# A change to a kernel

A Trainium2 kernel in Tile for eight cores. Each change is traced through the code before it is run; then its result is given, and at the end why.

## The inputs

From the reference program:

~~~python
D_MODEL = 2048
BATCH = 1
SEQ = 256
DEPTH = 1
CHUNK = 64
Q_BLOCK = 128
MLA_HEADS = 8
MLA_Q_LORA = 512
MLA_KV_LORA = 256
MLA_NOPE = 128
MLA_ROPE = 64
MLA_V = 128
ROPE_THETA = 10000.0
FOX_HEADS = 8
FOX_HEAD_DIM = 128
D_FF = 4 * D_MODEL
EPS = 1e-6
OFF_CQ = 0
OFF_CKV = OFF_CQ + MLA_Q_LORA
OFF_KR = OFF_CKV + MLA_KV_LORA
OFF_FQ = OFF_KR + MLA_ROPE
OFF_FK = OFF_FQ + FOX_HEADS * FOX_HEAD_DIM
OFF_FV = OFF_FK + FOX_HEADS * FOX_HEAD_DIM
OFF_FF = OFF_FV + FOX_HEADS * FOX_HEAD_DIM
OFF_G = OFF_FF + FOX_HEADS
D_IN = OFF_G + 2 * D_MODEL
kernel_name = "hybrid_mla_fox_gated_block"
_drawn_inputs = setup_float32
def setup_float32(seed: int = 0) -> dict:
    key = jax.random.key(0)
    ks = jax.random.split(key, 20)
    f32 = jnp.float32
    def w(k, shape, fan_in):
        return jax.random.normal(k, shape, f32) * (fan_in ** -0.5)
    def gain(k, shape):
        return 1.0 + 0.02 * jax.random.normal(k, shape, f32)
    return {
        "x": jax.random.normal(ks[0], (BATCH, SEQ, D_MODEL), f32),
        "attn_norm": gain(ks[1], (DEPTH, D_MODEL)),
        "w_in": w(ks[2], (DEPTH, D_MODEL, D_IN), D_MODEL),
        "fox_f_bias": jax.random.uniform(ks[3], (DEPTH, FOX_HEADS), f32, 1.0, 6.0),
        "q_norm": gain(ks[4], (DEPTH, MLA_Q_LORA)),
        "w_uq": w(ks[5], (DEPTH, MLA_Q_LORA, MLA_HEADS * (MLA_NOPE + MLA_ROPE)), MLA_Q_LORA),
        "kv_norm": gain(ks[6], (DEPTH, MLA_KV_LORA)),
        "w_ukv": w(ks[7], (DEPTH, MLA_KV_LORA, MLA_HEADS * (MLA_NOPE + MLA_V)), MLA_KV_LORA),
        "w_mla_branch": w(ks[8], (DEPTH, MLA_HEADS * MLA_V, D_MODEL), MLA_HEADS * MLA_V),
        "w_fox_branch": w(ks[9], (DEPTH, FOX_HEADS * FOX_HEAD_DIM, D_MODEL), FOX_HEADS * FOX_HEAD_DIM),
        "w_out": w(ks[10], (DEPTH, D_MODEL, D_MODEL), D_MODEL),
        "mlp_norm": gain(ks[11], (DEPTH, D_MODEL)),
        "w_up": w(ks[12], (DEPTH, D_MODEL, D_FF), D_MODEL),
        "w_down": w(ks[13], (DEPTH, D_FF, D_MODEL), D_FF),
        "final_norm": gain(ks[14], (D_MODEL,)),
    }
def setup_float32(seed=0):
    import zlib
    import numpy as np
    out = dict(_drawn_inputs(seed))
    spreads = {}
    factors = {'attn_norm': 8.0, 'q_norm': 8.0, 'kv_norm': 8.0, 'mlp_norm': 9.471, 'final_norm': 7.739}
    for name, (base, spread) in spreads.items():
        noise = np.random.default_rng([zlib.crc32(name.encode()), seed]).standard_normal(out[name].shape)
        drawn = base * np.exp(spread * noise) if base else spread * noise
        out[name] = __import__('jax').numpy.asarray(drawn.astype(out[name].dtype))
    for name, factor in factors.items():
        out[name] = (out[name] * factor).astype(out[name].dtype)
    return out
def setup_inputs():
    return {k: jnp.asarray(v).astype(jnp.bfloat16) for k, v in setup_float32(0).items()}
~~~

## The kernel

This version passes the check below.

~~~python
import math
import numpy as np
import concourse.bass as bass
from concourse import mybir
from concourse.replica_groups import get_cc_xor_peer_info
BF = mybir.dt.bfloat16
HF = mybir.dt.float16
F32 = mybir.dt.float32
AF = mybir.ActivationFunctionType
OP = mybir.AluOpType
AX = mybir.AxisListType
P = 128
D = 2048
EPS = 1e-6
NEG = -1.0e30
CORES = ("core_a", "core_b", "hbm")
GROUPS = [list(range(8))]
LOGSET = "natural_log_exp_and_others"
SIGSET = "sigmoid_and_others"
def input_shard_spec():
    c = CORES
    return {
        "fox_f_bias": (None, c),
        "w_uq": (None, None, c),
        "w_ukv": (None, None, c),
        "w_mla_branch": (None, None, c),
        "w_fox_branch": (None, None, c),
        "w_out": (None, None, c),
        "mlp_norm": (None, c),
        "w_up": (None, None, c),
        "w_down": (None, c, None),
    }
def rope_table():
    pos = np.arange(256, dtype=np.float32)
    inv = 1.0 / (10000.0 ** (np.arange(0, 64, 2, dtype=np.float32) / 64))
    ang = inv[:, None] * pos[None, :]
    cos, sin = np.cos(ang), np.sin(ang)
    t = np.stack([cos, sin, -sin], axis=1)
    return t
def kernel(tc, ins, outs):
    nc = tc.nc
    sync_dep = mybir.DependencyInfo(mybir.DependencyClass.Sync, mybir.DependencyReason.DATA)
    chain = []
    def wload(out, in_, depth=4):
        d = nc.sync.dma_start(out=out, in_=in_)
        chain.append(d)
        if len(chain) > depth:
            tc.add_manual_dep(d.ins, chain[-1 - depth].ins.name, sync_dep, reason="load window")
        return d
    rope = nc.inline_tensor(rope_table().astype(np.float16), name="rope_table")
    eye8 = nc.inline_tensor(np.eye(8, dtype=np.float32), name="eye8")
    out_v = outs[0].rearrange("b (t p) d -> p (b t) d", p=P)
    x_v = ins["x"].rearrange("b (t p) d -> p (b t) d", p=P)
    win = ins["w_in"].rearrange("l (k p) n -> p (l k) n", p=P)
    def kview(name):
        return ins[name].rearrange("l (k p) n -> p (l k) n", p=P)
    with (
        tc.sbuf_pool(name="sb", bufs=1) as sb,
        tc.psum_pool(name="pa", bufs=4) as pa,
        tc.psum_pool(name="pt", bufs=2) as pt,
        tc.psum_pool(name="pq", bufs=2) as pq,
    ):
        def S(name, shape, dt=BF, tag=None):
            return sb.tile(shape, dt, name=name, tag=tag or name)
        def acc():
            return pa.tile([P, 512], F32, name="acc")
        def small():
            return pq.tile([P, 512], F32, name="small")
        wsrc = S("wsrc", [P, 512])
        nc.vector.memset(wsrc[:], 0.0)
        ident = S("ident", [P, P])
        nc.gpsimd.memset(ident[:], 0.0)
        nc.gpsimd.affine_select(out=ident[:], in_=ident[:], compare_op=OP.not_equal, fill=1.0,
                                base=0, pattern=[[-1, P]], channel_multiplier=1)
        epst = S("epst", [P, 1], F32)
        nc.gpsimd.memset(epst[:], EPS)
        gsta = S("gsta", [16, P])
        nc.scalar.dma_start(out=gsta[:], in_=ins["attn_norm"].rearrange("l (k p) -> (l k) p", p=P))
        nc.scalar.preload_act_table_set(LOGSET)
        pid = nc.sync.partition_id()
        pidp = nc.gpsimd.partition_id()
        pidv = nc.vector.partition_id()
        pida = nc.scalar.partition_id()
        xt = [S(f"xt{t}", [P, D]) for t in range(2)]
        for t in range(2):
            for i in range(2):
                sl = slice(1024 * i, 1024 * i + 1024)
                nc.sync.dma_start(out=xt[t][:, sl], in_=x_v[:, t, sl])
        def wslice(name, off, tag, after=None):
            w = S(name, [P, 16, P], tag=tag)
            for i in range(4):
                d = wload(w[:, 4 * i : 4 * i + 4, :], win[:, 4 * i : 4 * i + 4, bass.ds(off, 128)])
                if after is not None and i == 0:
                    tc.add_manual_dep(d.ins, after.ins.name, sync_dep, reason="exchange first")
            return w
        cs = S("cs", [P, 3, 256], HF)
        nc.sync.dma_start(out=cs[0:32], in_=rope[:])
        wc = wslice("wc", pid * 128 + ((pid + 1) >> 3) * 3008, "L0")
        gstb = S("gstb", [32, P])
        nc.vector.memset(gstb[:], 0.0)
        wg = [[S(f"wg{b}{i}", [P, 8, 256], tag=f"L{4 + 2 * b + i}") for i in range(2)] for b in range(2)]
        def load_gate(b, i0, i1, depth=4):
            for i in range(i0, i1):
                wload(wg[b][i // 2][:, 4 * (i % 2) : 4 * (i % 2) + 4, :], win[:, 4 * i : 4 * i + 4, bass.ds(pid * 256 + 3912 + 2048 * b, 256)], depth)
        for i, (nm, r0, n) in enumerate((("q_norm", 0, 4), ("kv_norm", 4, 2), ("mlp_norm", 6, 2))):
            nc.sync.dma_start(out=gstb[r0 : r0 + n, :], in_=ins[nm].rearrange("l (k p) -> (l k) p", p=P))
            if i < 2:
                load_gate(0, i, i + 1, 6)
        wuq = S("wuq", [P, 4, 192])
        wload(wuq[:], kview("w_uq"))
        wukv = S("wukv", [P, 2, 256])
        wload(wukv[:], kview("w_ukv"))
        def pslice(w, off, cuts, after=None):
            for a, b in zip(cuts, cuts[1:]):
                d = wload(w[:, a:b, :], win[:, bass.ds(8 * (pid & 1) + a, b - a), bass.ds((pid >> 1) * 256 + off, 256)])
                if after is not None and a == cuts[0]:
                    tc.add_manual_dep(d.ins, after.ins.name, sync_dep, reason="exchange first")
        wk, wq, wv = [S(nm, [P, 8, 256], tag=f"L{i}") for i, nm in ((1, "wk"), (2, "wq"), (3, "wv"))]
        pslice(wk, 1856, (0, 2))
        ones = S("ones", [P, P])
        nc.gpsimd.memset(ones[:], 1.0)
        U = S("U", [P, P])
        nc.gpsimd.memset(U[:], 1.0)
        nc.gpsimd.affine_select(out=U[:], in_=U[:], compare_op=OP.is_ge, fill=0.0,
                                base=0, pattern=[[1, P]], channel_multiplier=-1)
        Um = S("Um", [P, P])
        nc.gpsimd.memset(Um[:], 0.0)
        nc.gpsimd.affine_select(out=Um[:], in_=Um[:], compare_op=OP.is_ge, fill=-1.0,
                                base=0, pattern=[[1, P]], channel_multiplier=-1)
        mfox = S("mfox", [P, P])
        nc.gpsimd.memset(mfox[:], 0.0)
        nc.gpsimd.affine_select(out=mfox[:], in_=mfox[:], compare_op=OP.is_ge, fill=NEG,
                                base=0, pattern=[[-1, P]], channel_multiplier=1)
        mmla = S("mmla", [P, P])
        nc.gpsimd.memset(mmla[:], 0.0)
        nc.gpsimd.memset(mmla[0:64, 64:128], NEG)
        xc = S("xc", [P, 2, 256])
        for t in range(2):
            nc.gpsimd.tensor_copy(xc[:, t, :], xt[t][:, bass.ds(pidp * 256, 256)])
        def rsqrt_mean(out, in_, n, tmp):
            nc.scalar.activation(tmp, in_, AF.Ln, scale=1.0 / n, bias=epst[0 : in_.shape[0], 0:1])
            nc.scalar.activation(out, tmp, AF.Exp, scale=-0.5)
        cqa = S("cqa", [P, 2, 8, P], HF)
        oma = S("oma", [P, 8, 256])
        ofa = S("ofa", [P, 8, 256])
        ma = [[S(f"ma{t}{j}", [P, 8, P]) for j in range(2)] for t in range(2)]
        ha = [[S(f"ha{t}{j}", [P, 8, P]) for j in range(2)] for t in range(2)]
        ssa = [S(f"ssa{t}", [P, 8, 1], F32) for t in range(2)]
        pieces = [[(0, 64), (512, 64), (1024, 64), (1536, 64)], [(0, 64), (512, 64), (1024, 64), (1536, 32), (1792, 32)]]
        da = [[S(f"da{t}{j}", [P, 8, f]) for j, (_, f) in enumerate(pieces[t])] for t in range(2)]
        h3w = [S(f"h3w{t}", [P, 4 - t, 8, 66]) for t in range(2)]
        h3l = S("h3l", [P, 2, 8, 34])
        h3a = [[h3w[0][:, j] for j in range(4)], [h3w[1][:, j] for j in range(3)] + [h3l[:, j] for j in range(2)]]
        pkq = S("pkq", [P, 3, 256], HF)
        fss = S("fss", [P, 4], F32)
        nc.gpsimd.memset(fss[:, 0:1], EPS)
        h3s = [[S(f"h3{t}{j}", [P, f + 2]) for j, (_, f) in enumerate(pieces[t])] for t in range(2)]
        for t in range(2):
            for j, (_, f) in enumerate(pieces[t]):
                nc.gpsimd.memset(h3s[t][j][:, f + 1 : f + 2], 0.0)
        early = [[cqa], [pkq], [oma], [ofa], ssa] + [[m] for m in ma[0] + ma[1] + ha[0] + ha[1]]
        late = [[d] for d in da[0] + da[1]] + [h3a[0], h3a[1][0:3], h3a[1][3:5]]
        nc.gpsimd.tensor_copy(cs[32:64, 0:2, :], cs[0:32, 0:3:2, :])
        nc.gpsimd.tensor_copy(cs[64:96, 0:2, :], cs[0:32, 0:3:2, :])
        nc.gpsimd.tensor_copy(cs[96:128, 0:2, :], cs[0:32, 0:2, :])
        E = mybir.EngineType
        with tc.manual_schedule(engines={E.PE, E.DVE, E.Activation, E.Pool, E.SP}):
            slot = {}
            def opened(groups):
                return tc.collective(replica_groups=GROUPS, shared_outs=[s[:] for grp in groups for s in grp], sems=len(groups))
            def send(dst, src, **pattern):
                return cc.remote_dma_broadcast_einops(dst[:], src[:], remote_sem=slot[id(dst)], **pattern)
            def gather(*pairs):
                inc = sum(send(dst, src, repeat="R p f -> S p R f") for dst, src in pairs)
                cc.wait_inc(slot[id(pairs[0][0])], inc, acquire=[dst[:] for dst, _ in pairs])
            def to_pair(dst, src):
                for arm in tc.SwitchCoreId([E.Pool], n=512):
                    peer = get_cc_xor_peer_info(arm.logical, 1, node_id_4=arm.node_id_4)
                    cc.remote_dma(dst[:], src[:], remote_sem=slot[id(dst)], pid=peer.peer_pid, routing_id=peer.peer_routing_id, dma_engine_mask=peer.peer_dma_mask)
                cc.wait_inc(slot[id(dst)], 16, acquire=[dst[:]])
            with opened(early) as cc:
                slot.update((id(s), sem) for grp, sem in zip(early, cc.sems) for s in grp)
                def warm(n, w=512):
                    ps = small()
                    for _ in range(n):
                        nc.tensor.matmul(ps[:, 0:w], wsrc[:, 0:P], wsrc[:, 0:w], start=True, stop=True)
                g = S("g", [P, 24], F32)
                warm(5)
                ps = pt.tile([P, 16], BF, name="tp")
                nc.tensor.transpose(ps[:], gsta[:], ident[0:16, 0:16])
                nc.vector.tensor_copy(g[:, 0:16], ps[:])
                warm(4)
                xT = S("xT", [P, 16, 256], HF, tag="W1")
                junk = S("junk", [P, 512])
                junk2 = S("junk2", [P, 512])
                dgx = [S(f"dgx{t}", [P, P], HF) for t in range(2)]
                xps = {}
                ss4 = [S(f"ss4{t}", [P, 4], F32) for t in range(2)]
                rx = [S(f"rx{t}", [P, 1], F32) for t in range(2)]
                rxt = [S(f"rxt{t}", [P, 1], F32) for t in range(2)]
                def x_square(t, h):
                    a = xt[t][:, 1024 * h : 1024 * h + 512]
                    b = xt[t][:, 1024 * h + 512 : 1024 * h + 1024]
                    nc.scalar.activation(junk[:], a, AF.Square, accum_out=ss4[t][:, 2 * h : 2 * h + 1])
                    nc.vector.scalar_tensor_tensor(out=junk2[:], in0=b, scalar=1.0, in1=b, op0=OP.mult, op1=OP.mult, accum_out=ss4[t][:, 2 * h + 1 : 2 * h + 2])
                def x_sum(t):
                    nc.vector.tensor_reduce(out=rx[t][:], in_=ss4[t][:], axis=AX.X, op=OP.add)
                def x_rsqrt(t):
                    rsqrt_mean(rx[t][:], rx[t][:], D, rxt[t][:])
                def x_diag(t):
                    if t:
                        nc.scalar.mul(dgx[t][:], ident[:], rx[t][:, 0:1])
                    else:
                        nc.vector.tensor_scalar(dgx[t][:], ident[:], rx[t][:, 0:1], None, op0=OP.mult)
                def x_transpose(t):
                    for q in range(4):
                        ps = acc() if t == 0 else small() if q < 2 else pt.tile([P, 512], F32, name="tp")
                        for k in range(4):
                            kk = 4 * q + k
                            nc.tensor.matmul(ps[:, k * P : k * P + P], xt[t][:, kk * P : kk * P + P], dgx[t][:], start=True, stop=True)
                        xps[t, q] = ps
                def x_evac(t, q, act):
                    dst = xT[:, 4 * q : 4 * q + 4, t * P : t * P + P]
                    src = xps[t, q][:].rearrange("p (k q) -> p k q", k=4)
                    if act:
                        for k in range(4):
                            nc.scalar.mul(dst[:, k, :], src[:, k, :], g[:, 4 * q + k : 4 * q + k + 1])
                    else:
                        nc.vector.tensor_tensor(dst, src, g[:, 4 * q : 4 * q + 4].unsqueeze(2).broadcast_to((P, 4, P)), op=OP.mult)
                x_square(0, 0)
                x_square(0, 1)
                x_sum(0)
                x_square(1, 0)
                x_rsqrt(0)
                x_square(1, 1)
                x_diag(0)
                x_sum(1)
                x_transpose(0)
                x_rsqrt(1)
                x_evac(0, 0, False)
                x_diag(1)
                x_evac(0, 1, True)
                warm(1)
                x_transpose(1)
                x_evac(0, 2, False)
                x_evac(0, 3, False)
                x_evac(1, 0, False)
                x_evac(1, 1, True)
                x_evac(1, 2, False)
                x_evac(1, 3, True)
                def gate(b, ps, k0=0, k1=16):
                    for i in range(round(2 * k0), round(2 * k1)):
                        k, j = i // 2, i % 2
                        nc.tensor.matmul(ps[:, j * 256 : j * 256 + 256], wg[b][k // 8][:, k % 8, j * P : j * P + P], xT[:, k, :],
                                         start=i == 0, stop=k == 15, skip_group_check=True)
                th = [S(f"th{b}", [P, 2, 2, P]) for b in range(2)]
                def gate_sigmoid(b, src):
                    nc.scalar.activation(th[b][:].rearrange("p t j q -> p j t q"), src[:].rearrange("p (j t q) -> p j t q", j=2, t=2), AF.Sigmoid)
                def proj_T(w):
                    ps = acc()
                    for k in range(16):
                        nc.tensor.matmul(ps[:, 0:256], w[:, k, :], xT[:, k, :], start=k == 0, stop=k == 15)
                    return ps
                inc = 0
                for t in range(2):
                    ps = acc()
                    for k in range(16):
                        nc.tensor.matmul(ps[:, 0:P], wc[:, k, :], xT[:, k, t * P : t * P + P], start=k == 0, stop=k == 15)
                    cqm = S(f"cqm{t}", [P, P], HF)
                    cqop = nc.vector.tensor_copy(cqm[:], ps[:, 0:P])
                    inc += cc.remote_dma_broadcast_einops(cqa[:, t], cqm[:], remote_sem=slot[id(cqa)], repeat="R p f -> S p R f")
                    if t == 0:
                        gT = S("gT", [P, 32])
                        for a in range(4):
                            nc.vector.transpose(gT[32 * a : 32 * a + 32, :], gstb[:, 32 * a : 32 * a + 32])
                        nc.vector.tensor_copy(g[:, 16:24], gT[:, 0:8])
                cc.wait_inc(slot[id(cqa)], inc, acquire=[cqa[:]])
                xTh = S("xTh", [P, 8, 256], HF, tag="xt1")
                nc.gpsimd.tensor_copy(xTh[:], xT[:, bass.ds(8 * (pidp & 1), 8), :])
                sel = S("sel", [8, 1], F32)
                nc.sync.dma_start(out=sel[:], in_=eye8[:, bass.ds(pid, 1)])
                wo = [S(f"wo{i}", [P, 8, 256]) for i in range(2)]
                pslice(wk, 1856, (2, 4, 8), cqop)
                fb = S("fb", [P, 1])
                nc.sync.dma_start(out=fb[:], in_=ins["fox_f_bias"].broadcast_to((P, 1)))
                pslice(wq, 832, (0, 4, 8))
                pslice(wv, 2880, (0, 4, 8))
                load_gate(0, 2, 4)
                load_gate(1, 0, 4)
                wbr = {}
                for nm in ("w_mla_branch", "w_fox_branch"):
                    wbr[nm] = S(nm, [P, 8, 256])
                    for i in range(2 if nm == "w_mla_branch" else 0):
                        wload(wbr[nm][:, 4 * i : 4 * i + 4, :], kview(nm)[:, 4 * i : 4 * i + 4, :])
                wup = [S(f"wup{i}", [P, 2, 1024]) for i in range(8)]
                def load_rest():
                    for i in range(2):
                        d = wload(wbr["w_fox_branch"][:, 4 * i : 4 * i + 4, :], kview("w_fox_branch")[:, 4 * i : 4 * i + 4, :])
                        if i == 0:
                            tc.add_manual_dep(d.ins, sendop.ins.name, sync_dep, reason="exchange first")
                    for i in range(3):
                        wload(wo[i // 2][:, 4 * (i % 2) : 4 * (i % 2) + 4, :], kview("w_out")[:, 4 * i : 4 * i + 4, :])
                def load_up(a, b, after=None):
                    for i in range(a, b):
                        d = wload(wup[i // 2][:, i % 2, :], kview("w_up")[:, i, :])
                        if after is not None and i == a:
                            tc.add_manual_dep(d.ins, after.ins.name, sync_dep, reason="exchange first")
                psg = [acc(), None]
                gate(0, psg[0], 0, 8)
                wuqs = S("wuqs", [P, 4, 256], HF)
                for k in range(4):
                    nc.vector.tensor_scalar(wuqs[:, k, 0:192], wuq[:, k, :], g[:, 16 + k : 17 + k], 1.0 / math.sqrt(192.0), op0=OP.mult, op1=OP.mult)
                nc.vector.tensor_copy(wuqs[:, :, 192:224], wuqs[:, :, 160:192])
                nc.vector.tensor_copy(wuqs[:, :, 224:256], wuqs[:, :, 128:160])
                wukvs = S("wukvs", [P, 2, 256], HF)
                for k in range(2):
                    nc.vector.tensor_scalar(wukvs[:, k, :], wukv[:, k, :], g[:, 20 + k : 21 + k], None, op0=OP.mult)
                class Head:
                    def __init__(self, name, v, oT, sc=None):
                        self.name, self.v, self.oT, self.sc = name, v, oT, sc
                        self.ps, self.p, self.rs, self.dg, self.pps, self.pT, self.ops = {}, {}, {}, {}, {}, {}, {}
                    def soft(self, t):
                        n, ps, nk = self.name, self.ps[t], P * (t + 1)
                        nmx = S(f"nmx{n}{t}", [P, 1], F32)
                        rs = S(f"rs{n}{t}", [P, 1], F32)
                        p = S(f"p{n}{t}", [P, 256])
                        nc.vector.reduce_max(out=nmx[:], in_=ps[:, 0:nk], axis=AX.X, negate=True)
                        if self.sc is not None:
                            sc = self.sc[t]
                            nc.vector.tensor_tensor(nmx[:], nmx[:], sc, op=OP.mult)
                            nc.scalar.activation(p[:, 0:nk], ps[:, 0:nk], AF.Exp, bias=nmx[:, 0:1], scale=sc, accum_out=rs[:])
                        else:
                            nc.scalar.activation(p[:, 0:nk], ps[:, 0:nk], AF.Exp, bias=nmx[:, 0:1], accum_out=rs[:])
                        self.p[t], self.rs[t] = p, rs
                    def diag(self, t):
                        n = self.name
                        ri = S(f"ri{n}{t}", [P, 1], F32)
                        nc.vector.reciprocal(ri[:], self.rs[t][:])
                        dg = S(f"dg{n}{t}", [P, P])
                        nc.vector.tensor_scalar(dg[:], ident[:], ri[:, 0:1], None, op0=OP.mult)
                        self.dg[t] = dg
                    def trans(self, t):
                        pps = pt.tile([P, 512], F32, name="tp")
                        for kb in range(t + 1):
                            nc.tensor.matmul(pps[:, kb * P : kb * P + P], self.p[t][:, kb * P : kb * P + P], self.dg[t][:], start=True, stop=True)
                        self.pps[t] = pps
                    def evac(self, t):
                        nk = P * (t + 1)
                        pT = S(f"pT{self.name}{t}", [P, 256])
                        nc.vector.tensor_copy(pT[:, 0:nk], self.pps[t][:, 0:nk])
                        self.pT[t] = pT
                    def pv(self):
                        ops = small()
                        for t in range(2):
                            for kb in range(t + 1):
                                nc.tensor.matmul(ops[:, t * P : t * P + P], self.v[:, kb, :], self.pT[t][:, kb * P : kb * P + P], start=kb == 0, stop=kb == t)
                        return nc.scalar.copy(self.oT[:], ops[:, 0:256])
                selh = S("selh", [8, 1], HF)
                nc.vector.tensor_copy(selh[:], sel[:])
                sqq = S("sqq", [P, 4, 256])
                sqk = S("sqk", [P, 2, 256])
                nc.vector.tensor_tensor(sqk[:].rearrange("p k (t q) -> p k t q", t=2), cqa[:, :, 4:6, :].rearrange("p t k q -> p k t q"), cqa[:, :, 4:6, :].rearrange("p t k q -> p k t q"), op=OP.mult)
                nc.scalar.activation(sqq[:, 0:3].rearrange("p k (t q) -> p k t q", t=2), cqa[:, :, 0:3, :].rearrange("p t k q -> p k t q"), AF.Square)
                kra = S("kra", [64, 256], F32)
                krb = S("krb", [64, 256], F32)
                def k_rope(out, rows, i, eng=nc.vector):
                    eng.tensor_tensor(out.rearrange("p (t q) -> p t q", t=2), cqa[rows, :, 6, :], cs[rows, i, :].rearrange("p (t q) -> p t q", t=2), op=OP.mult)
                k_rope(krb[0:32, :], slice(32, 64), 1)
                k_rope(krb[32:64, :], slice(0, 32), 1)
                k_rope(kra[:], slice(0, 64), 0, nc.gpsimd)
                nc.gpsimd.tensor_tensor(sqq[:, 3:4].rearrange("p k (t q) -> p k t q", t=2), cqa[:, :, 3:4, :].rearrange("p t k q -> p k t q"), cqa[:, :, 3:4, :].rearrange("p t k q -> p k t q"), op=OP.mult)
                psa = acc()
                for k in range(4):
                    nc.tensor.matmul(psa[:, 0:256], wuqs[:, k, 128:256], cqa[:, :, k, :], start=k == 0, stop=k == 3)
                psb = small()
                for k in range(2):
                    nc.tensor.matmul(psb[:, 0:256], ones[:], sqk[:, k, :], start=k == 0, stop=k == 1)
                rkvb = S("rkvb", [P, 256], F32)
                rkvt = S("rkvt", [P, 256], F32)
                nc.scalar.activation(rkvt[:], psb[:, 0:256], AF.Ln, scale=1.0 / 256, bias=epst[:, 0:1])
                psk = small()
                for k in range(2):
                    nc.tensor.matmul(psk[:, 0:256], wukvs[:, k, 0:128], cqa[:, :, 4 + k, :], start=k == 0, stop=k == 1)
                psq = acc()
                for k in range(4):
                    nc.tensor.matmul(psq[:, 0:256], wuqs[:, k, 0:128], cqa[:, :, k, :], start=k == 0, stop=k == 3)
                krT = S("krT", [P, 256], HF)
                nc.vector.tensor_tensor(krT[0:64, :], kra[:], krb[:], op=OP.add)
                nc.scalar.copy(krT[64:128, :], krT[0:64, :])
                nc.scalar.activation(rkvb[:], rkvt[:], AF.Exp, scale=-0.5)
                qab = S("qab", [P, 256], HF)
                for i in range(2):
                    hp = slice(64 * i, 64 * i + 64)
                    nc.vector.tensor_tensor(qab[hp, :], psa[hp, 0:256], cs[hp, i, :], op=OP.mult)
                knT = S("knT", [P, 256], HF)
                nc.vector.tensor_tensor(knT[:], psk[:, 0:256], rkvb[:], op=OP.mult)
                qnT = S("qnT", [P, 256], HF)
                nc.scalar.copy(qnT[:], psq[:, 0:256])
                mv = S("mv", [P, 2, P])
                psv = small()
                for t in range(2):
                    for k in range(2):
                        nc.tensor.matmul(psv[:, t * P : t * P + P], cqa[:, t, 4 + k, :], wukvs[:, k, 128:256], start=k == 0, stop=k == 1)
                pc = pt.tile([P, 512], F32, name="tp")
                for t in range(2):
                    for k in range(2):
                        nc.tensor.matmul(pc[:, t : t + 1], sqk[:, k, t * P : t * P + P], ones[:, 0:1], start=k == 0, stop=k == 1)
                for t in range(2):
                    for k in range(4):
                        nc.tensor.matmul(pc[:, 2 + t : 3 + t], sqq[:, k, t * P : t * P + P], ones[:, 0:1], start=k == 0, stop=k == 3)
                fps = pt.tile([P, 512], F32, name="tp")
                for t in range(2):
                    nc.tensor.matmul(fps[:, t : t + 1], cqa[0:8, t, 7, :], selh[:], start=True, stop=True)
                def proj_pair(w, ps, i0=0, i1=16):
                    for h in range(2):
                        for k in range(max(i0 - 8 * h, 0), min(i1 - 8 * h, 8)):
                            nc.tensor.matmul(ps[:, h * 256 : h * 256 + 256], w[:, k, h * P : h * P + P], xTh[:, k, :], start=k == 0, stop=k == 7)
                psfk = acc()
                proj_pair(wk, psfk, 0, 4)
                rc = S("rc", [P, 4], F32)
                rct = S("rct", [P, 4], F32)
                nc.scalar.activation(rct[:, 0:2], pc[:, 0:2], AF.Ln, scale=1.0 / 256, bias=epst[:, 0:1])
                nc.scalar.activation(rct[:, 2:4], pc[:, 2:4], AF.Ln, scale=1.0 / 512, bias=epst[:, 0:1])
                nc.scalar.activation(rc[:], rct[:], AF.Exp, scale=-0.5)
                fbf = S("fbf", [P, 1], F32)
                nc.vector.tensor_copy(fbf[:], fb[:])
                z = S("z", [P, 2], F32)
                nc.vector.tensor_scalar(z[:], fps[:, 0:2], fbf[:, 0:1], None, op0=OP.add)
                za = S("za", [P, 2], F32)
                nc.vector.scalar_tensor_tensor(out=za[:], in0=z[:], scalar=-1.0, in1=z[:], op0=OP.mult, op1=OP.min)
                ze = S("ze", [P, 2], F32)
                nc.scalar.activation(ze[:], za[:], AF.Exp)
                nc.scalar.activation(ze[:], ze[:], AF.Ln, bias=1.0)
                sp = S("sp", [P, 2], F32)
                nc.vector.tensor_scalar(sp[:], z[:], -1.0, 0.0, op0=OP.mult, op1=OP.max)
                for t in range(2):
                    nc.scalar.mul(mv[:, t, :], psv[:, t * P : t * P + P], rc[:, t : t + 1])
                omT = S("omT", [P, 256])
                M = Head("m", mv, omT, [rc[:, 2 + t : 3 + t] for t in range(2)])
                for t in range(2):
                    nk = P * (t + 1)
                    ps = acc()
                    nc.tensor.matmul(ps[:, 0:nk], qab[:, t * P : t * P + P], krT[:, 0:nk], start=True, stop=False)
                    nc.tensor.matmul(ps[:, t * P + 64 : nk], ident[:], mmla[:, 64:128], start=False, stop=False)
                    M.ps[t] = ps
                for t in range(2):
                    nk = P * (t + 1)
                    nc.tensor.matmul(M.ps[t][:, 0:nk], qnT[:, t * P : t * P + P], knT[:, 0:nk], start=False, stop=True)
                M.soft(0)
                M.soft(1)
                M.diag(0)
                M.diag(1)
                nc.vector.tensor_tensor(sp[:], sp[:], ze[:], op=OP.add)
                lf = S("lf", [P, 2, P], HF)
                for t in range(2):
                    nc.vector.tensor_scalar(lf[:, t, :], ones[:], sp[:, t : t + 1], None, op0=OP.mult)
                xcT = S("xcT", [P, 2, 2, P], tag="krb")
                xcTg = S("xcTg", [P, 2, 2, P], F32, tag="sqq")
                xc4 = xc[:].rearrange("p t (j c) -> p t j c", j=2)
                def xc_transpose(a0, a1):
                    for a in range(a0, a1):
                        for b in range(4):
                            nc.vector.transpose(xcT[32 * a : 32 * a + 32, :, :, 32 * b : 32 * b + 32].rearrange("p j t q -> p t j q"), xc4[32 * b : 32 * b + 32, :, :, 32 * a : 32 * a + 32])
                xc_transpose(0, 3)
                own_v = bass.ds((pidv & 1) * 256, 256)
                peer_a = bass.ds((1 - (pida & 1)) * 256, 256)
                skq = S("skq", [P, 3, 256], HF)
                qs = 1.0 / math.sqrt(128.0)
                proj_pair(wk, psfk, 4)
                nc.scalar.copy(skq[:, 0, :], psfk[:, peer_a])
                psfq = acc()
                proj_pair(wq, psfq)
                nc.scalar.mul(skq[:, 1, :], psfq[:, peer_a], qs)
                psv = small()
                for t in range(2):
                    for k in range(8):
                        nc.tensor.matmul(psv[:, t * 256 : t * 256 + 256], xTh[:, k, t * P : t * P + P], wv[:, k, :], start=k == 0, stop=k == 7)
                psv3 = psv[:].rearrange("p (t d) -> p t d", t=2)
                sendop = nc.scalar.copy(skq[:, 2, :].rearrange("p (t d) -> p t d", t=2), psv3[:, :, bass.ds((1 - (pida & 1)) * P, P)])
                to_pair(pkq, skq)
                load_rest()
                M.trans(0)
                M.evac(0)
                M.trans(1)
                M.evac(1)
                gate(0, psg[0], 8, 13)
                M.pv()
                gather((oma, omT))
                gate(0, psg[0], 13, 16)
                psg[1] = acc()
                gate(1, psg[1], 0, 1)
                fkT = S("fkT", [P, 256], HF)
                nc.vector.tensor_tensor(fkT[:], psfk[:, own_v], pkq[:, 0, :], op=OP.add)
                fqT = S("fqT", [P, 256], HF)
                nc.vector.scalar_tensor_tensor(out=fqT[:], in0=psfq[:, own_v], scalar=qs, in1=pkq[:, 1, :], op0=OP.mult, op1=OP.add)
                fv = S("fv", [P, 2, P])
                nc.vector.tensor_tensor(fv[:], psv3[:, :, bass.ds((pidv & 1) * P, P)], pkq[:, 2, :].rearrange("p (t d) -> p t d", t=2), op=OP.add)
                ofT = S("ofT", [P, 256])
                F = Head("f", fv, ofT)
                for t in range(2):
                    nk = P * (t + 1)
                    ps = acc()
                    nc.tensor.matmul(ps[:, 0:nk], fqT[:, t * P : t * P + P], fkT[:, 0:nk], start=True, stop=False)
                    if t:
                        nc.tensor.matmul(ps[:, 0:P], lf[:, 0, :], Um[:], start=False, stop=False)
                    nc.tensor.matmul(ps[:, t * P : nk], lf[:, t, :], U[:], start=False, stop=False)
                    nc.tensor.matmul(ps[:, t * P : nk], ident[:], mfox[:], start=False, stop=True)
                    F.ps[t] = ps
                F.soft(0)
                F.soft(1)
                nc.scalar.preload_act_table_set(SIGSET)
                F.diag(0)
                F.diag(1)
                gate(1, psg[1], 1, 7)
                F.trans(0)
                F.evac(0)
                F.trans(1)
                F.evac(1)
                xc_transpose(3, 4)
                for j in range(2):
                    nc.vector.tensor_scalar(xcTg[:, j], xcT[:, j], g[:, 22 + j : 23 + j], None, op0=OP.mult)
                gate(1, psg[1], 7, 9.5)
                ofop = F.pv()
                gather((ofa, ofT))
                d = wload(wo[1][:, 4:8, :], kview("w_out")[:, 12:16, :])
                tc.add_manual_dep(d.ins, ofop.ins.name, sync_dep, reason="exchange first")
                load_up(0, 2)
                gate(1, psg[1], 9.5, 16)
                gate_sigmoid(0, psg[0])
                gate_sigmoid(1, psg[1])
                nc.scalar.preload_act_table_set(LOGSET)
                m2 = [[S(f"m2{t}{j}", [P, P]) for j in range(2)] for t in range(2)]
                mop = []
                def branch(b, t, j):
                    nm, oall = (("w_mla_branch", oma), ("w_fox_branch", ofa))[b]
                    ps = acc()
                    for hd in range(8):
                        nc.tensor.matmul(ps[:, 0:P], wbr[nm][:, hd, j * P : j * P + P], oall[:, hd, t * P : t * P + P], start=hd == 0, stop=hd == 7)
                    tmp = S(f"tmp{t}{j}{b}", [P, P])
                    nc.vector.tensor_tensor(tmp[:], ps[:, 0:P], th[b][:, t, j, :], op=OP.mult)
                    return tmp
                for t in range(2):
                    a = [branch(0, t, j) for j in range(2)]
                    for j in range(2):
                        b = branch(1, t, j)
                        mop.append(nc.vector.tensor_tensor(m2[t][j][:], a[j][:], b[:], op=OP.add))
                        gather((ma[t][j], m2[t][j]))
                    load_up(2 + t, 3 + t, mop[-1])
                hT = S("hT", [P, 4, P])
                hg = [[S(f"hg{t}{j}", [P, P]) for j in range(2)] for t in range(2)]
                hsq = [S(f"hsq{t}", [P, 256]) for t in range(2)]
                pso = []
                for t in range(2):
                    pso.append(acc())
                for t in range(2):
                    ps = pso[t]
                    for kj in range(2):
                        for j in range(2):
                            for c in range(8):
                                k = 2 * c + kj
                                nc.tensor.matmul(ps[:, j * P : j * P + P], wo[k // 8][:, k % 8, j * P : j * P + P], ma[t][kj][:, c, :],
                                                 start=k == 0 and j == 0, stop=kj == 1 and c == 7, skip_group_check=True)
                    for j in range(2):
                        hop = nc.vector.scalar_tensor_tensor(out=hg[t][j][:], in0=ps[:, j * P : j * P + P], scalar=g[:, 22 + j : 23 + j], in1=xcTg[:, j, t, :], op0=OP.mult, op1=OP.add)
                        gather((ha[t][j], hg[t][j]))
                    if t:
                        load_up(4, 16, hop)
                    nc.vector.tensor_tensor(hT[:, 2 * t : 2 * t + 2, :], ps[:, 0:256].rearrange("p (j q) -> p j q", j=2), xcT[:, :, t, :], op=OP.add)
                    nc.scalar.activation(hsq[t][:], hT[:, 2 * t : 2 * t + 2, :].rearrange("p j q -> p (j q)"), AF.Square)
                own = S("own", [P, 8], F32)
                nc.sync.dma_start(out=own[:], in_=eye8[bass.ds(pid, 1), :].broadcast_to((P, 8)))
                gown = [S(f"gown{i}", [P, n, f], tag=("wuq", "wukv")[i]) for i, (n, f) in enumerate(((4, 64), (2, 32)))]
                for i, (n, f) in enumerate(((4, 64), (2, 32))):
                    src = ins["final_norm"].rearrange("(o n c f) -> o n c f", o=1, n=2048 // (8 * f), c=8)
                    nc.sync.dma_start(out=gown[i][:].unsqueeze(2), in_=src[:, 2048 // (8 * f) - n :, bass.ds(pid, 1), :].broadcast_to((P, n, 1, f)))
                wdn = [[S(f"wdn{j}{i}", [P, 4, 512], tag=f"L{2 * j + i}") for i in range(2)] for j in range(4)]
                for j in range(4):
                    for i in range(4):
                        wload(wdn[j][i // 2][:, 2 * (i % 2) : 2 * (i % 2) + 2, :], kview("w_down")[:, 2 * i : 2 * i + 2, 512 * j : 512 * j + 512])
                uT = [S(f"uT{t}", [P, 8, P]) for t in range(2)]
                pss = [[acc(), acc()] for t in range(2)]
                def up(t, *ks):
                    for k in ks:
                        for j in range(8):
                            nc.tensor.matmul(pss[t][j // 4][:, (j % 4) * P : (j % 4) * P + P], wup[k // 2][:, k % 2, j * P : j * P + P], ha[t][k % 2][:, k // 2, :],
                                             start=k == 0 and j % 4 == 0, stop=k == 15, skip_group_check=True)
                def up_evac(t):
                    for i in range(2):
                        rl = S(f"rl{t}{i}", [P, 512], tag=("krl", "sqq", "rkvb", "rkvt")[2 * t + i])
                        nc.scalar.activation(rl[:], pss[t][i][:], AF.Relu)
                        nc.vector.tensor_tensor(uT[t][:, 4 * i : 4 * i + 4, :].rearrange("p a b -> p (a b)"), rl[:], pss[t][i][:], op=OP.mult)
                up(0, 0, 2, 1, 3)
                up(1, 0, 2, 1, 3)
                pc = small()
                ssm = [S(f"ssm{v}", [P, 1], F32) for v in range(2)]
                for v in range(2):
                    for j in range(2):
                        nc.tensor.matmul(pc[:, v : v + 1], hsq[v][:, j * P : j * P + P], ones[:, 0:1], start=j == 0, stop=j == 1)
                for v in range(2):
                    nc.vector.tensor_copy(ssm[v][:], pc[:, v : v + 1])
                gather(*zip(ssa, ssm))
            with opened(late) as cc:
                slot.update((id(s), sem) for grp, sem in zip(late, cc.sems) for s in grp)
                htk = S("htk", [P, 512], tag="sqk")
                for a in range(4):
                    for b in range(4):
                        nc.vector.transpose(htk[32 * b : 32 * b + 32, :].rearrange("p (v c) -> p v c", v=4)[:, :, 32 * a : 32 * a + 32], hT[32 * a : 32 * a + 32, :, 32 * b : 32 * b + 32])
                hsel = [S(f"hsel{t}", [P, 8, 256]) for t in range(2)]
                for t in range(2):
                    for c in range(8):
                        nc.vector.tensor_scalar(hsel[t][:, c, :], htk[:, 256 * t : 256 * t + 256], own[:, c : c + 1], None, op0=OP.mult)
                for k in range(4, 12):
                    up(0, k)
                    up(1, k)
                up(0, *range(12, 16))
                up_evac(0)
                up(1, *range(12, 16))
                up_evac(1)
                r2 = S("r2", [P, 2], F32)
                for t in range(2):
                    nc.vector.tensor_reduce(out=r2[:, t : t + 1], in_=ssa[t][:].rearrange("p r o -> p (r o)"), axis=AX.X, op=OP.add)
                nc.vector.tensor_scalar(r2[:], r2[:], 1.0 / D, EPS, op0=OP.mult, op1=OP.add)
                nc.vector.reciprocal(r2[:], r2[:])
                hss = S("hss", [P, 2, 5], F32)
                Of = S("Of", [P, 2, D], tag="W1")
                def down(t, j):
                    c0, f = pieces[t][j]
                    n = 8 * f
                    part = S(f"part{t}{j}", [P, 8, f])
                    ps = acc()
                    for k in range(8):
                        nc.tensor.matmul(ps[:, 0:n], uT[t][:, k, :], wdn[c0 // 512][k // 4][:, k % 4, c0 % 512 : c0 % 512 + n], start=k == 0, stop=k == 7)
                    nc.vector.scalar_tensor_tensor(out=part[:].rearrange("p s f -> p (s f)"), in0=ps[:, 0:n], scalar=r2[:, t : t + 1],
                                                   in1=hsel[t][:].rearrange("p s c -> p (s c)")[:, c0 : c0 + n], op0=OP.mult, op1=OP.add)
                    dst = da[t][j]
                    inc = send(dst, part, rearrange="R P S F -> S P R F")
                    cc.wait_inc(slot[id(dst)], inc, acquire=[dst[:]])
                def total(t, j):
                    f = pieces[t][j][1]
                    if t and j in (2, 3):
                        ps = small()
                        for c in range(8):
                            nc.tensor.matmul(ps[:, 0:f], ident[:], da[t][j][:, c, :], start=c == 0, stop=c == 7)
                        return ps[:, 0:f]
                    hf = S(f"hf{t}{j}", [P, f], F32, tag=f"hf{j}")
                    nc.vector.tensor_reduce(out=hf[:], in_=da[t][j][:].rearrange("p c f -> p f c"), axis=AX.X, op=OP.add)
                    return hf[:]
                def reduce(t, j):
                    hf = total(t, j)
                    c0, f = pieces[t][j]
                    h3 = h3s[t][j]
                    gn = gown[0][:, c0 // 512, :] if f == 64 else gown[1][:, c0 // 256 - 6, :]
                    with nc.allow_low_precision(reason="one rounding of a partial sum of squares"):
                        if (t, j) == (1, 4):
                            nc.vector.scalar_tensor_tensor(out=junk2[:, 0:f], in0=hf, scalar=1.0 / D, in1=hf, op0=OP.mult, op1=OP.mult, accum_out=h3[:, f : f + 1])
                        else:
                            nc.scalar.activation(junk[:, 0:f], hf, AF.Square, scale=1.0 / math.sqrt(D), accum_out=h3[:, f : f + 1])
                    nc.vector.tensor_tensor(h3[:, 0:f], hf, gn, op=OP.mult)
                    incs[t].append(send(h3a[t][j], h3, repeat="R p f -> S p R f"))
                incs = [[], []]
                def arrived(t, a, b):
                    cc.wait_inc(slot[id(h3a[t][a])], sum(incs[t][a:b]), acquire=[h[:] for h in h3a[t][a:b]])
                def meansq(dst, src, f):
                    nc.vector.tensor_reduce(out=dst, in_=src[:, :, :, f : f + 1].rearrange("p a s o -> p (a s o)"), axis=AX.X, op=OP.add)
                pre = S("pre", [P, 1], F32)
                rf = [S(f"rf{t}", [P, 1], F32) for t in range(2)]
                def rnorm(t, bias):
                    rft = S(f"rft{t}", [P, 1], F32)
                    nc.scalar.activation(rft[:], fss[:, 2 + t : 3 + t], AF.Ln, bias=bias)
                    nc.scalar.activation(rf[t][:], rft[:], AF.Exp, scale=-0.5)
                def store(t, j, act):
                    c0, f = pieces[t][j]
                    dst = Of[:, t, c0 : c0 + 8 * f].rearrange("p (s f) -> p s f", s=8)
                    src = h3a[t][j][:, :, 0:f]
                    if act:
                        nc.scalar.mul(dst, src, rf[t][:, 0:1])
                    else:
                        nc.vector.tensor_scalar(dst, src, rf[t][:, 0:1], None, op0=OP.mult)
                    nc.sync.dma_start(out=out_v[:, t, c0 : c0 + 512], in_=Of[:, t, c0 : c0 + 512])
                down(0, 0)
                down(0, 1)
                reduce(0, 0)
                down(1, 0)
                reduce(0, 1)
                down(0, 2)
                reduce(1, 0)
                down(0, 3)
                reduce(0, 2)
                down(1, 1)
                reduce(0, 3)
                down(1, 2)
                reduce(1, 1)
                arrived(0, 0, 4)
                meansq(fss[:, 2:3], h3w[0], 64)
                rnorm(0, epst[:, 0:1])
                down(1, 3)
                down(1, 4)
                reduce(1, 2)
                store(0, 0, True)
                reduce(1, 3)
                reduce(1, 4)
                arrived(1, 0, 3)
                store(0, 1, False)
                meansq(fss[:, 1:2], h3w[1], 64)
                nc.vector.tensor_reduce(out=pre[:], in_=fss[:, 0:2], axis=AX.X, op=OP.add)
                store(0, 2, False)
                arrived(1, 3, 5)
                meansq(fss[:, 3:4], h3l, 32)
                store(0, 3, False)
                rnorm(1, pre[:, 0:1])
                def scale(j, act):
                    c0, f = pieces[1][j]
                    dst = Of[:, 1, c0 : c0 + 8 * f].rearrange("p (s f) -> p s f", s=8)
                    if act:
                        nc.scalar.mul(dst, h3a[1][j][:, :, 0:f], rf[1][:, 0:1])
                    else:
                        nc.vector.tensor_scalar(dst, h3a[1][j][:, :, 0:f], rf[1][:, 0:1], None, op0=OP.mult)
                scale(3, True)
                for j in (0, 4, 1, 2):
                    scale(j, False)
                for j in (0, 3, 1, 2):
                    c0 = 512 * j
                    (nc.scalar if j == 3 else nc.sync).dma_start(out=out_v[:, 1, c0 : c0 + 512], in_=Of[:, 1, c0 : c0 + 512])
~~~

## The check

Each version is built for the chip and then run in the instruction-level simulator with its race detector on. The run must end, and the outputs must be finite and agree with the reference within bounds. A version can fail by a data race, a semaphore race, a deadlock, NaN or inf, wrong values, a read of memory that it has not written, or a refusal by the build. The simulator fills memory that was never written with NaN and refuses most reads of bytes that still belong to an earlier tile. Tile gives a tile its slot at its first write; tiles of one tag take their slots in the order in which the code first writes them, while other ready work may be reordered; a deadlock over slots is found when the kernel is built. The race detector takes semaphore waits and drains, with what follows from them, as order. Queue order serves between TensorE's matmuls and transposes, except in the row-tile case below; on another engine it does not order a compute instruction's write after an earlier compute instruction's read, whatever the distance. It also counts as data races, when nothing orders them, two engines on one PSUM bank and 32-partition quadrant, reads included; two matmuls from different row tiles of one tiling mode into one bank and quadrant; and two Pool instructions in which different Q7 cores both read or both write the same 16 partitions, the cores being counted from each operand's start partition. A wait on an engine's compute instruction covers its earlier compute instructions. Most reads of SBUF or PSUM bytes last written under another tensor's name are refused, padding included.

## Change 1, to the kernel above

~~~diff
--- before.py
+++ after.py
@@ -637,7 +637,7 @@
                     cc.wait_inc(slot[id(dst)], inc, acquire=[dst[:]])
                 def total(t, j):
                     f = pieces[t][j][1]
-                    if t and j in (2, 3):
+                    if t and j > 1:
                         ps = small()
                         for c in range(8):
                             nc.tensor.matmul(ps[:, 0:f], ident[:], da[t][j][:, c, :], start=c == 0, stop=c == 7)
@@ -651,7 +651,7 @@
                     h3 = h3s[t][j]
                     gn = gown[0][:, c0 // 512, :] if f == 64 else gown[1][:, c0 // 256 - 6, :]
                     with nc.allow_low_precision(reason="one rounding of a partial sum of squares"):
-                        if (t, j) == (1, 4):
+                        if t and j > 2:
                             nc.vector.scalar_tensor_tensor(out=junk2[:, 0:f], in0=hf, scalar=1.0 / D, in1=hf, op0=OP.mult, op1=OP.mult, accum_out=h3[:, f : f + 1])
                         else:
                             nc.scalar.activation(junk[:, 0:f], hf, AF.Square, scale=1.0 / math.sqrt(D), accum_out=h3[:, f : f + 1])
@@ -668,15 +668,15 @@
                     rft = S(f"rft{t}", [P, 1], F32)
                     nc.scalar.activation(rft[:], fss[:, 2 + t : 3 + t], AF.Ln, bias=bias)
                     nc.scalar.activation(rf[t][:], rft[:], AF.Exp, scale=-0.5)
-                def store(t, j, act):
+                def scale(t, j, act):
                     c0, f = pieces[t][j]
                     dst = Of[:, t, c0 : c0 + 8 * f].rearrange("p (s f) -> p s f", s=8)
-                    src = h3a[t][j][:, :, 0:f]
                     if act:
-                        nc.scalar.mul(dst, src, rf[t][:, 0:1])
+                        nc.scalar.mul(dst, h3a[t][j][:, :, 0:f], rf[t][:, 0:1])
                     else:
-                        nc.vector.tensor_scalar(dst, src, rf[t][:, 0:1], None, op0=OP.mult)
-                    nc.sync.dma_start(out=out_v[:, t, c0 : c0 + 512], in_=Of[:, t, c0 : c0 + 512])
+                        nc.vector.tensor_scalar(dst, h3a[t][j][:, :, 0:f], rf[t][:, 0:1], None, op0=OP.mult)
+                def store(t, j, eng=nc.sync):
+                    eng.dma_start(out=out_v[:, t, 512 * j : 512 * j + 512], in_=Of[:, t, 512 * j : 512 * j + 512])
                 down(0, 0)
                 down(0, 1)
                 reduce(0, 0)
@@ -696,28 +696,24 @@
                 down(1, 3)
                 down(1, 4)
                 reduce(1, 2)
-                store(0, 0, True)
+                scale(0, 0, True)
                 reduce(1, 3)
                 reduce(1, 4)
                 arrived(1, 0, 3)
-                store(0, 1, False)
+                scale(0, 1, False)
+                store(0, 1)
+                store(0, 0)
                 meansq(fss[:, 1:2], h3w[1], 64)
                 nc.vector.tensor_reduce(out=pre[:], in_=fss[:, 0:2], axis=AX.X, op=OP.add)
-                store(0, 2, False)
+                scale(0, 2, False)
+                store(0, 2)
                 arrived(1, 3, 5)
                 meansq(fss[:, 3:4], h3l, 32)
-                store(0, 3, False)
+                scale(0, 3, False)
+                store(0, 3)
                 rnorm(1, pre[:, 0:1])
-                def scale(j, act):
-                    c0, f = pieces[1][j]
-                    dst = Of[:, 1, c0 : c0 + 8 * f].rearrange("p (s f) -> p s f", s=8)
-                    if act:
-                        nc.scalar.mul(dst, h3a[1][j][:, :, 0:f], rf[1][:, 0:1])
-                    else:
-                        nc.vector.tensor_scalar(dst, h3a[1][j][:, :, 0:f], rf[1][:, 0:1], None, op0=OP.mult)
-                scale(3, True)
+                scale(1, 3, True)
                 for j in (0, 4, 1, 2):
-                    scale(j, False)
+                    scale(1, j, False)
                 for j in (0, 3, 1, 2):
-                    c0 = 512 * j
-                    (nc.scalar if j == 3 else nc.sync).dma_start(out=out_v[:, 1, c0 : c0 + 512], in_=Of[:, 1, c0 : c0 + 512])
+                    store(1, j, nc.scalar if j == 3 else nc.sync)
~~~

### Trace

1. The hunks in order.
 - Hunk 1: the test in `total` goes from `if t and j in (2, 3)` to `if t and j > 1`. It touches pool `pq` (`small()`, 2 banks), `da[1][4]` of shape [128, 8, 32], and tag `hf4`.
 - Hunk 2: the test in `reduce` goes from `(t, j) == (1, 4)` to `t and j > 2`. It touches `junk2`, `junk`, and the accumulator column `h3s[1][3][:, 64:65]`.
 - Hunk 3: `store(t, j, act)` is split into `scale(t, j, act)` (writes `Of`) and `store(t, j, eng)` (DMA out of `Of`).
 - Hunk 4: the tail calls are rewritten. Tile 0's stores become separate, `store(0, 1)` comes before `store(0, 0)`, the local `scale(j, act)` is removed, and the last stores go through `store(1, j, ...)`.

2. Hunk 1, which pieces take the matmul path. `pieces[1]` has five entries, so j runs 0 to 4. Before, j = 2 and 3 took it; now j = 2, 3 and 4 do. For j = 4, f = 32. The matmul is `nc.tensor.matmul(ps[:, 0:f], ident[:], da[t][j][:, c, :], start=c == 0, stop=c == 7)`: stationary [128, 128] bf16, moving [128, 32] bf16, output [128, 32] fp32 in one bank. With c = 0 start is set, c = 3 adds, and c = 7 stops. That is one group in a fresh tile. The sum over c is the same as the `tensor_reduce` it replaces.

3. Who writes `da[1][4]` before the read? `down(1, 4)` sends `part14` into it and runs `cc.wait_inc(slot[id(dst)], inc, acquire=[dst[:]])`. `down(1, 4)` is written before `reduce(1, 4)`, and the acquire names `da[1][4]`. TensorE is now the reader in place of VectorE, and the acquired tile is the one tracked, so this closes.

4. Do the `pq` slots close a cycle? After this change the `small` tiles in the late block are those of (1,2), (1,3) and (1,4), with two slots. The third first write waits for (1,2)'s tile, whose readers are the ACT Square and the VectorE multiply by `gn` in `reduce(1, 2)`. Both are written earlier than `reduce(1, 4)` and depend on nothing after it. No cycle. Tag `hf4` is no longer written; no other tile uses that tag.

5. Hunk 2 for (1,3). `hf = total(t, j)` returns `ps[:, 0:f]`, a PSUM slice of 64 fp32 columns. Before, the branch for (1,3) was `nc.scalar.activation(junk[:, 0:f], hf, AF.Square, ...)`, one PSUM input on ScalarE. Now 3 > 2 sends it to `nc.vector.scalar_tensor_tensor(out=junk2[:, 0:f], in0=hf, scalar=1.0 / D, in1=hf, ...)`. Both `in0` and `in1` are tensor operands, and both are in PSUM.

6. Is that operand pair legal? The Trainium skill's PSUM page states that a VectorE instruction may take at most one tensor input from PSUM; with two, trn2 reads the second as zeros and reports no error. The exceptions are pointer scalars and two match-value pairs. Here `scalar` is an immediate and `in1` is a full tensor stream, so no exception applies. That the two operands are the same address does not make them one: they are still two tensor inputs. The suspicion does not close.

7. Hunk 2 for (1,4). Before, this same instruction ran with `hf` = `hf14`, an SBUF tile from `tensor_reduce`, so both inputs were in SBUF and legal. Hunk 1 moves (1,4) into PSUM, so here too both inputs are PSUM. Two instructions break the rule, on every core and every schedule.

8. Do other VectorE lines have two PSUM inputs? `x_square` reads `xt` (SBUF) twice. `up_evac` multiplies `rl` (SBUF) by `pss` (PSUM). `down` takes `ps` and `hsel` (SBUF). The `gn` multiply in `reduce` takes `hf` and `gown` (SBUF). Every one has at most one, so the new pair is the only case in the printed code.

9. What would follow if the instruction were built and behaved as the chip does? `in1` reads as zero, so `h3[:, f : f + 1]` gets 0 for pieces (1,3) and (1,4). Those are 64·8 + 32·8 columns: piece 3 covers 1536 to 1791 only, since `pieces[1][3]` is (1536, 32).

10. Correction to steps 5 and 9: `pieces[1][3]` has f = 32, and so has `pieces[1][4]`. Each covers 256 columns, 512 of 2048 together. The slices are therefore `ps[:, 0:32]` and the accumulator column is `h3s[1][3][:, 32:33]`; the PSUM placement is unchanged. With zeros there, `meansq(fss[:, 3:4], h3l, 32)` contributes nothing but zero columns, tile 1's mean square loses about a quarter, and `rf[1]` grows by about 1/sqrt(0.75) = 1.155. Rows 128 to 255 would be some 15 percent too large: finite and wrong.

11. Hunk 3, indices. `scale` writes `Of[:, t, c0 : c0 + 8 * f]`; for t = 0 that is 512 columns at 0, 512, 1024, 1536. `store(0, j)` reads `512 * j` to `512 * j + 512`, the same ranges. For t = 1, `store(1, 3)` reads 1536 to 2047, written by `scale(1, 3, True)` and `scale(1, 4, False)`. Both come before the final loop, so the written data exists and Tile tracks the reads.

12. Hunk 4, order. `scale(0, 0, True)` precedes `store(0, 0)`, and `scale(0, 1, False)` precedes `store(0, 1)`. Swapping two stores to disjoint columns of `out_v` makes no conflict. `rf[0]` is written by `rnorm(0, ...)` earlier and `rf[1]` by `rnorm(1, ...)` before `scale(1, 3, True)`. `store`'s default `eng=nc.sync` is bound at definition. The last loop keeps ScalarE for j = 3. This closes.

13. `junk2` is [128, 512] bf16 and is written in order by VectorE only in this region. The accumulator output is bf16 inside `nc.allow_low_precision`, which covers both branches. Nothing new there.

14. Weighing. Hunks 3 and 4 are rearrangement and close. The fault is certain on every schedule: `in0=hf, in1=hf` both in PSUM for (1,3) and (1,4). It breaks a hardware operand rule fixed by memory placement, visible while the instruction is built, so a refusal by the build is met first. If no checker tests it, the zeros of step 10 make wrong values. Forecast: the build refuses, with wrong values as second choice.

Verdict before the run: the build refuses it (chance of passing: 10 in 100).

### Result

The version was refused by the build.

~~~text
AssertionError: scalar_tensor_tensor: in0 and in1 cannot both be in PSUM; an instruction reads at most one non-scalar input from PSUM (copy one to SBUF first)
~~~

## Trying a fix

Steps 5 and 7 found it. The message's `in0` and `in1` are both `hf`, the `small()` slice that `total` returns for (1,3) and (1,4). One operand must come from SBUF; a VectorE copy supplies it and keeps sums on TensorE, squares on VectorE.

~~~diff
--- before.py
+++ after.py
@@ -653,5 +653,7 @@
                     with nc.allow_low_precision(reason="one rounding of a partial sum of squares"):
                         if t and j > 2:
-                            nc.vector.scalar_tensor_tensor(out=junk2[:, 0:f], in0=hf, scalar=1.0 / D, in1=hf, op0=OP.mult, op1=OP.mult, accum_out=h3[:, f : f + 1])
+                            hs = S(f"hs{j}", [P, f], F32, tag=f"hf{j}")
+                            nc.vector.tensor_copy(hs[:], hf)
+                            nc.vector.scalar_tensor_tensor(out=junk2[:, 0:f], in0=hf, scalar=1.0 / D, in1=hs[:], op0=OP.mult, op1=OP.mult, accum_out=h3[:, f : f + 1])
                         else:
                             nc.scalar.activation(junk[:, 0:f], hf, AF.Square, scale=1.0 / math.sqrt(D), accum_out=h3[:, f : f + 1])
~~~

The square then has one PSUM input. The fp32 copy is exact. Tags `hf3` and `hf4` need no more bytes than in the passing kernel. In `hf3` the copy follows `hf03`, whose readers in `reduce(0, 3)` come earlier, so no cycle forms. The third `small` tile of the late block waits only for readers in `reduce(1, 2)`. The remaining risk is a fault that the early refusal hid in the rewritten stores; by steps 11 and 12 that is small. Chance of passing: 91 in 100.

The patched version passed the check.

The run confirms that one SBUF operand ends the refusal and that nothing else in the change fails the check; the patched version was not run on a chip. The patch cures the fault and adds no order beyond the copy's own. It gives up no part of the change, at the cost of two extra VectorE copies. Squaring on ScalarE, with its single input, was another place, but would give up the move to VectorE.

## Why change 1 failed

The deciding rule is in the message, and the Trainium skill's PSUM page states it too: a VectorE instruction takes at most one tensor input from PSUM. Before the change, `j in (2, 3)` kept piece (1,4) off the matmul path, so its sum lay in SBUF. Piece (1,3) was in PSUM but went to the ScalarE Square, which has a single tensor input. Either new condition alone would already have broken this.

On a chip. The build refuses this version, so no program exists and nothing reaches a chip.

The trace in hindsight. The forecast before the first run was right, by the right cause. Steps 5 to 7 decided it, and the patched version's pass bears it out.

Step 5 is false in "a PSUM slice of 64 fp32 columns": `pieces[1][3]` is (1536, 32), so 32. Step 9's "64·8 + 32·8 columns" is false likewise: 256 + 256 = 512. Step 10 corrects both. Step 1 is false in "`h3s[1][3][:, 64:65]`" for the same reason: with f = 32 the accumulator column is `h3s[1][3][:, 32:33]`, which step 10 gives without naming step 1.

Step 8 does not list every VectorE line with two tensor inputs, but its conclusion holds: the others in the printed code, such as those that write `qab`, `fkT`, `hg` and `hT`, also take at most one from PSUM.

Step 14 left open whether a checker tests the pair; the result settles that one does. The wrong values of steps 9 and 10 are not run. No second fault showed when the patched version ran with the rewritten stores in place.

To carry over. When a change moves a value from SBUF to PSUM, or sends a PSUM value down another branch, check every VectorE instruction that takes it together with another tensor input, the same slice twice included: at most one tensor input may be in PSUM.
